# Two-layer modulated transformer with attention and a final RMS-normalised projection

A Trainium2 kernel in Tile, and a series of changes to it. Each change is traced through the code, then its result is given.

The last stage multiplies the attention output by `w_out` for two token blocks `tb` and four column chunks of 512, over 32 steps `k`. Each step is an `mm3` of three matmuls on the `h`, `l` halves of split operands. `evac` and `part` multiply a PSUM sum by the gate `gbc`, add it to the residual tile in `x2` and put the sum of squares in `ss`; `finish` forms the inverse root, scales the chunks and stores them. For the last chunk, the weights of `k` 20 to 31 are kept in `held`, since their `tb` 1 steps stand in the code after all `tb` 0 steps. Tile orders the engines by data dependencies, and a tile waits for a free slot of its tag.

## The inputs

The reference program's inputs, by name, type and shape:

~~~text
x: float32 [1, 256, 2048]
c: float32 [1, 2048]
ctx: float32 [1, 256, 2048]
c_ctx: float32 [2048]
norm_g: float32 [2, 2048]
ada_w: float32 [2, 2048, 6144]
ada_b: float32 [2, 6144]
w_out: float32 [2, 4096, 2048]
fnet_w_in: float32 [1, 2048, 8192]
fnet_w_mix: float32 [1, 16, 256, 256]
attn_w_in: float32 [1, 2048, 9216]
attn_sink: float32 [1, 64]
gmlp_w_in: float32 [0, 2048, 12288]
gmlp_w_s: float32 [0, 16, 128, 128]
gmlp_b_s: float32 [0, 16, 128]
gmlp_ln_g: float32 [0, 4096]
gmlp_ln_b: float32 [0, 4096]
final_g: float32 [2048]
~~~

## The kernel

This version passes the check below. Parts that the changes do not touch are left out, as marked.

~~~python
from contextlib import ExitStack, nullcontext
import numpy as np
import concourse.bass as bass
import concourse.tile as tile
from concourse import mybir
from concourse._compat import with_exitstack
from concourse.masks import make_identity
F32 = mybir.dt.float32
F32R = mybir.dt.float32r
AF = mybir.ActivationFunctionType
ALU = mybir.AluOpType
AX = mybir.AxisListType
P = 128
D = 2048
KT = D // P
DB = 4096
NB = DB // P
N = 256
G = 16
GD = 256
NE = 6
EPS = 1e-6
@with_exitstack
def tile_dit(ctx: ExitStack, tc: tile.TileContext, a: dict, out: bass.AP):
    nc = tc.nc
    V, S, PE, GP = nc.vector, nc.scalar, nc.tensor, nc.gpsimd
    const = ctx.enter_context(tc.tile_pool(name="const", bufs=1))
    rawp = ctx.enter_context(tc.tile_pool(name="raw", bufs=3))
    wsp = ctx.enter_context(tc.tile_pool(name="ws", bufs=6))
    actp = ctx.enter_context(tc.tile_pool(name="act", bufs=20))
    pp = ctx.enter_context(tc.tile_pool(name="ps", bufs=8, space=bass.MemoryType.PSUM))
    dram = ctx.enter_context(tc.tile_pool(name="dram", bufs=1, space=bass.MemoryType.DRAM))
    def psum():
        return pp.tile([P, 512], F32, tag="ps", name="ps")
    def raw(src, q=None):
        t = rawp.tile([P, D], F32, tag="raw", name="raw")
        n = src.shape[-1]
        last_dma[0] = (q or nc.sync).dma_start(t[:, :n], src).ins
        return t
    last_dma = [None]
    def act(dt=F32):
        return actp.tile([P, 512], dt, tag="act", name="act")
    def cload(name, shape, q=None, pool=const):
        t = pool.tile(shape, F32, tag=name, name=name)
        (q or nc.gpsimd).dma_start(t, a[name])
        return t
    def split(h, l, src):
        S.copy(h, src)
        V.tensor_tensor(l, src, h.bitcast(F32), op=ALU.subtract)
    def ws(name, dt=F32):
        return wsp.tile([P, 1024], dt, tag="ws", name=name)
    def half_split(t, i):
        h, l = ws("wh", F32R), ws("wl", F32R)
        cast[0] = S.copy(h, t[:, i * 1024 : (i + 1) * 1024]).ins
        V.tensor_tensor(l, t[:, i * 1024 : (i + 1) * 1024], h.bitcast(F32), op=ALU.subtract)
        return h, l
    cast = [None]
    def ws_split(t):
        return [half_split(t, i) for i in range(2)]
    def mm3(o, wh, wl, xh, xl, start, stop):
        PE.matmul(o, wh, xh, start=start, stop=False)
        PE.matmul(o, wh, xl, start=False, stop=False)
        return PE.matmul(o, wl, xh, start=False, stop=stop).ins
    epsd = const.tile([P, 1], F32, name="epsd")
    GP.memset(epsd, EPS)
    def root(r, v, t, src, bias=None, between=lambda: None):
        first = S.activation(t, src, AF.Sqrt, bias=epsd if bias is None else bias, scale=1.0 / D).ins
        vi = V.tensor_scalar(v, src, 1.0 / D, EPS if bias is None else bias, op0=ALU.mult, op1=ALU.add).ins
        with tc.issue_after(vi):
            between()
        V.reciprocal(r, t)
        V.tensor_tensor(t, r, r, op=ALU.mult)
        V.scalar_tensor_tensor(t, t, -0.5, v, op0=ALU.mult, op1=ALU.mult)
        return first, V.scalar_tensor_tensor(r, t, 1.5, r, op0=ALU.add, op1=ALU.mult).ins
    ident = const.tile([P, P], F32, name="ident")
    make_identity(nc, ident)
    ones = const.tile([P, 1], F32, name="ones")
    GP.memset(ones, 1.0)
    mhalf = const.tile([P, 4], F32, name="mhalf")
    GP.memset(mhalf, -0.5)
    def bcast_rows(r4, dst):
        o = psum()
        for t in range(4):
            PE.matmul(o[:, t * P : (t + 1) * P], r4[:, t : t + 1].broadcast_to([P, P]), ident, start=True, stop=True)
        S.copy(dst, o)
    gs0 = const.tile([P, KT, 2], F32, name="gs0")
    sh0 = const.tile([P, KT, 2], F32, name="sh0")
    gt0 = const.tile([P, KT, 2], F32, name="gt0")
    gs1 = const.tile([P, KT, 2], F32, name="gs1")
    sh1 = const.tile([P, KT, 2], F32, name="sh1")
    gt1 = const.tile([P, KT, 1], F32, name="gt1")
# ... lines 92 to 95 left out
    root_set = const.tile([P, 1], F32, name="root_set")
    S.activation(root_set, epsd, AF.Sqrt)
    sel = const.tile([P, 2], F32, name="sel")
    V.tensor_reduce(sel, ident.rearrange("p (c s) -> p s c", s=32)[:, 0:2, :], axis=AX.X, op=ALU.add)
    def load_uh(g, kh, ld=raw):
        v = ld(a["wu"][g, kh])[:, : 8 * 2 * 127].rearrange("p (k s c) -> p k s c", k=8, s=2)
        m = wsp.tile([P, 8, 127], F32, tag="ws", name="wm")
        V.tensor_tensor(m, v[:, :, 0, :], v[:, :, 1, :], op=ALU.subtract)
        V.tensor_tensor(v[:, :, 0, :], v[:, :, 0, :], v[:, :, 1, :], op=ALU.add)
        return v[:, :, 0, :], m
    def wf(name, dt=F32):
        return wfp.tile([P, 1024], dt, tag="wf", name=name)
    def split_uh(v, m, nms=("m", "p")):
        fl = {}
        for nm, t in [(nm, {"m": m, "p": v}[nm]) for nm in nms]:
            l, h = (wf(f"w{nm}{x}", F32R)[:, : 8 * 127].rearrange("p (k c) -> p k c", k=8) for x in "lh")
            split(h, l, t)
            fl[nm] = (h, l)
        return fl
    def raw_u(src):
        ucnt[0] += 1
        if ucnt[0] % 4:
            return raw(src)
        t = rawu.tile([P, D], F32, tag="rawu", name="rawu")
        nc.sync.dma_start(t[:, : src.shape[-1]], src)
        return t
    ucnt = [0]
    def load_u(g):
        return [split_uh(*f) for f in [load_uh(g, kh, raw_u) for kh in range(2)]]
    lay0 = ctx.enter_context(ExitStack())
    adap = lay0.enter_context(tc.tile_pool(name="ada", bufs=1))
    hxp = lay0.enter_context(tc.tile_pool(name="hx", bufs=14))
    c32 = adap.tile([P, KT, 32], F32, name="c32")
# ... lines 129 to 131 left out
    def hxt(dt=F32):
        return hxp.tile([P, 512], dt, tag="hx", name="hx")
    def h_tile(k):
        return hxt(F32R) if k in outer else act(F32R)
    r_bc = adap.tile([P, 512], F32, name="r_bc")
# ... lines 137 to 140 left out
    sx = sta.enter_context(tc.tile_pool(name="sx", reuse_waits="tile", bufs=1))
    zd = [dram.tile([P, 512], F32, name=f"zd{b}") for b in range(NE)]
    wu0 = []
    with tc.tile_pool(name="st", reuse_waits="tile", bufs=1, side="right") as st, ExitStack() as sts:
        dm = sx.tile([P, 2, N], F32, name="dm")
        ss = st.tile([P, 4, 4], F32, name="ss")
        rr = st.tile([P, 4], F32, name="rr")
        f0 = st.tile([P, KT, 2], F32, name="f0")
        sh16 = st.tile([P, KT, 2], F32, name="sh16")
# ... lines 150 to 152 left out
        def raw_st(src):
            n = ring[0] % ring[1]
            ring[0] += 1
            if n < 3:
                t = rawp.tile([P, D], F32, tag="raw", name="raw")
            elif n < 5:
                t = st.tile([P, D], F32, tag="raw2", name="raw2", bufs=2)
            else:
                t = r3[0].tile([P, D], F32, tag="raw3", name="raw3")
            load(t[:, : src.shape[-1]], src)
            return t
        def load(dst, src):
            with tc.issue_after(last_dma[0]) if last_dma[0] else nullcontext():
                last_dma[0] = nc.sync.dma_start(dst, src).ins
        extp = []
        def ext(dt=F32):
            return extp[0].tile([P, 512], dt, tag="ext", name="ext")
# ... lines 170 to 174 left out
        def ada_load(n):
            i, which, kg = strips[n]
            adat[n] = raw_st(a["awp"][which, i, kg])
        for t in range(4):
            xn.append(sx.tile([P, D], F32, tag="xn", name="xn", bufs=4))
# ... lines 180 to 186 left out
        def pinned():
            return tc.issue_after(pe_end[0]) if pe_end[0] else nullcontext()
        def square(t, n=2, b=0):
            w = 2048 // n
            for c, f in enumerate((S, V)):
                dump = wsp.tile([P, 1024], F32, tag="ws", name="dump")[:, 0:w]
                x = xn[t][:, (b + c) * w : (b + c + 1) * w]
                o = ss[:, t, b + c : b + c + 1]
                if f is S:
                    S.activation(dump, x, AF.Square, accum_out=o)
                else:
                    V.tensor_tensor_reduce(dump, x, x, 1.0, 0.0, ALU.mult, ALU.add, o)
        def norm(s, between=lambda: None, under=lambda: None):
            q = slice(2 * s, 2 * s + 2)
            s2 = st.tile([P, 2], F32, name=f"s2{s}")
            with tc.issue_after(rend[0]) if s else nullcontext():
                V.tensor_reduce(s2, ss[:, q, 0 : 2 if s else 4], axis=AX.X, op=ALU.add)
            v, r, t = (st.tile([P, 2], F32, name=f"r{n}{s}") for n in "vrt")
            chain = root(r, v, t, s2, None, between)[1]
            dh = sx.tile([P, 2, N], F32R, name=f"dh{s}")
            dl = sx.tile([P, 2, N], F32R, name=f"dl{s}")
# ... lines 208 to 217 left out
        def xsplit(t, c):
            h, l = (sx.tile([P, 512], F32R, tag=f"xs{j}", name=f"xs{j}", bufs=4) for j in range(2))
            split(h, l, xn[t][:, c * 512 : (c + 1) * 512])
            xs[t, c] = (h, l)
# ... lines 222 to 233 left out
        def turn_x(s, kps):
            o = {kp: psum() for kp in kps}
            for tt in range(2):
                for kp in kps:
                    for kk in range(2):
                        pe_end[0] = PE.transpose(o[kp][:, kk * N + tt * P : kk * N + (tt + 1) * P], xn[2 * s + tt][:, (2 * kp + kk) * P : (2 * kp + kk + 1) * P], ident).ins
            return o
        def copy_x(s, kp, o):
            xT[kp][s] = hxt() if kp < 4 else act()
            if kp % 2:
                S.copy(xT[kp][s], o)
            else:
                V.tensor_copy(xT[kp][s], o)
        def x_load(kp):
            t = xT[kp][1] = hxt()
            load(t.rearrange("p (k n) -> p k n", k=2), a["xT"][:, 2 * kp : 2 * kp + 2, N : 2 * N])
# ... lines 250 to 264 left out
        def rows_of(which):
            r = st.tile([P, 512], F32, tag="rows", name="rows")
            S.copy(r, oa.pop(which))
            return r
        def turn():
# ... lines 270 to 276 left out
            mod = st.tile([P, 4, 2], F32, tag="mod", name="mod")
# ... lines 278 to 284 left out
        def z_load(i):
            if i:
                t = [wf("wr"), wf("wr"), (ws if i == 2 else wf)("wr")]
            else:
                t = [sx.tile([P, D], F32, tag="xn", name="xn", bufs=4) for _ in range(2)]
# ... lines 290 to 294 left out
        def z_split(i, t):
            h, l = ((wf if i % 2 else ws)(n, F32R) for n in ("wh", "wl"))
            split(h, l, t)
            return h, l
# ... lines 299 to 311 left out
        def z_x(k):
            h, l = (ext(F32R), ext(F32R)) if k else (hxt(F32R), hxt(F32R))
            for s in range(2):
                q = slice(s * N, (s + 1) * N)
                t = xT[k // 2][s][:, (k % 2) * N : (k % 2 + 1) * N]
                V.scalar_tensor_tensor(t, t, gs0[:, k, s : s + 1], r_bc[:, q], op0=ALU.mult, op1=ALU.mult)
                S.activation(h[:, q], t, AF.Identity, bias=sh0[:, k, s : s + 1])
                z_l[k] = V.scalar_tensor_tensor(l[:, q], t, sh0[:, k, s : s + 1], h[:, q].bitcast(F32), op0=ALU.add, op1=ALU.subtract).ins
            zx[k] = (h, l)
        def z_step(k, bs=range(NE)):
            if not zo:
                zo.extend(psum() for _ in range(NE))
            with pinned():
                for b in bs:
                    pe_end[0] = mm3(zo[b], *zw[k][b], *zx[k], k == 0, k == KT - 1)
            if NE - 1 in bs:
                zx.pop(k)
# ... lines 329 to 408 left out
        wfp = us.enter_context(tc.tile_pool(name="wfp", reuse_waits="tile", bufs=8))
        extp.append(sts.enter_context(tc.tile_pool(name="extp", reuse_waits="tile", bufs=10, side="right")))
        r3.append(sts.enter_context(tc.tile_pool(name="raw3", reuse_waits="tile", bufs=1, side="right")))
        ub = us.enter_context(tc.tile_pool(name="ub", reuse_waits="tile", bufs=1))
        ch = ub.tile([P, 4, P], F32R, name="ch")
        cl = ub.tile([P, 4, P], F32R, name="cl")
        ring[:] = 0, 6
        for i in range(4):
            for j in range(4):
# ... lines 418 to 436 left out
                if i == 2 and j == 2:
                    cst = wsp.tile([P, 4, P], F32, tag="ws", name="cst")
# ... lines 439 to 450 left out
    uc = us.enter_context(tc.tile_pool(name="uc", reuse_waits="tile", bufs=2, side="right"))
    mk = cload("mk", [96, G], pool=adap)
    wsr = wsp.tile([P, 512], F32, tag="ws", name="wsr")
# ... lines 454 to 459 left out
    ua = us.enter_context(tc.tile_pool(name="ua", reuse_waits="tile", bufs=2))
    def load_m(g):
        m = uc.tile([P, 2, GD], F32, tag="m", name="m", bufs=1) if g else wsp.tile([P, 2, GD], F32, tag="ws", name="m")
        (nc.scalar if g else nc.gpsimd).dma_start(m, a["wm"][g])
        mt = wsp.tile([P, 2, GD], F32, tag="ws", name="mt")
        lr = uc.tile([P, 2, GD], F32R, tag="ml", name="ml")
        mh = uc.tile([P, 2, GD], F32R, tag="mh", name="mh")
# ... lines 467 to 477 left out
        pqh = ua.tile([P, 512], F32R, tag="pqh", name="pqh")
        pql = ua.tile([P, 512], F32R, tag="pql", name="pql")
        split(pqh, pql, o)
        sp = ua.tile([96, GD], F32R, tag="sp", name="sp")
# ... lines 482 to 485 left out
    fd = [dram.tile([P, 512], F32, name=f"fd{b}") for b in range(NB)]
    rawu = us.enter_context(tc.tile_pool(name="rawu", reuse_waits="tile", bufs=1))
    up = us.enter_context(tc.tile_pool(name="up", reuse_waits="tile", bufs=2))
    asp = up.tile([96, 2, 130], F32R, name="asp", bufs=1)
    for g in range(G):
        w = load_u(g) if g else wu0
        if g == 0:
            am = []
            for i in range(2):
                mh = up.tile([P, 2, P], F32R, name=f"mh{i}", bufs=1)
                ml = up.tile([P, 2, P], F32R, name=f"ml{i}", bufs=1)
# ... lines 497 to 503 left out
        def part(xs, ks=range(KT)):
            for nm, c0, c1 in xs:
                if nm not in oa:
                    oa[nm] = psum()[0:127, 0 : 2 * (c1 - c0)].rearrange("p (s j) -> p s j", s=2)
            for k in ks:
                for nm, c0, c1 in xs:
                    wh, wl = w[k // 8][nm]
                    h, l = hx[k]
                    mm3(oa[nm], wh[:, k % 8, :], wl[:, k % 8, :], h[:, :, c0:c1], l[:, :, c0:c1], k == 0, k == KT - 1)
# ... lines 513 to 517 left out
        if g == 0:
# ... lines 519 to 522 left out
            osl = up.tile([32, 2, 130], F32, name="osl", bufs=1)
            S.copy(osl, o2[32:64])
            osp = up.tile([32, 2, 130], F32, name="osp", bufs=1)
# ... lines 526 to 537 left out
        ph = up.tile([127, 2, 130], F32R, tag="aph", name="aph")
        pl = up.tile([127, 2, 130], F32R, tag="apl", name="apl")
        split(ph, pl, oa["p"])
        def mix(g=g, mh=mh, ml=ml, ph=ph, pl=pl, pqh=pqh, pql=pql, sp=sp):
            for db in range(2):
# ... lines 543 to 551 left out
                gsb = up.tile([P, 2, P], F32, tag="gsb", name="gsb")
                S.copy(gsb, gv)
                ft = up.tile([P, 2, N], F32, tag="ft", name="ft")
# ... lines 555 to 561 left out
    def ada_done(i):
        layer, which, dst = ((0, 2, gt0), (1, 1, gs1), (1, 0, sh1), (1, 2, gt1))[i]
        ns = dst.shape[-1]
        V.tensor_tensor(dst, acc[:, i, 0, :, 0:ns], acc[:, i, 1, :, 0:ns], op=ALU.add)
        V.tensor_tensor(dst, dst, adab[:, layer, which, :, 0:ns], op=ALU.add)
        if (layer, which) == (1, 1):
            V.scalar_tensor_tensor(dst, dst, 1.0, ng[:, 1], op0=ALU.add, op1=ALU.mult)
    def ada_jobs():
        for pieces in ((0,), (1, 2, 3)):
            for kh in range(2):
                cb = adat.tile([P, 2, 1024], F32, tag="cb", name="cb")
# ... lines 573 to 589 left out
    adat = lay0.enter_context(tc.tile_pool(name="adat", bufs=1))
    junk = adat.tile([P, 1024], F32, name="junk")
    acc = adat.tile([P, 4, 2, KT, 2], F32, name="acc")
    with tc.tile_pool(name="yp", reuse_waits="tile", bufs=32) as ypool:
        ys = []
        for b in range(NB):
            y = ypool.tile([P, 512], F32, tag="y", name="y")
# ... lines 597 to 610 left out
        with tc.tile_pool(name="zp", reuse_waits="tile", bufs=2) as zp:
            def z_out(b, o):
                y = ys[b]
                z = zp.tile([P, 512], F32, tag="z", name="z")
# ... lines 615 to 621 left out
            for kg in range(4):
                wr = rawp.tile([P, D], F32, tag="raw", name="raw")
# ... lines 624 to 641 left out
            for b in range(NE):
                z = zp.tile([P, 512], F32, tag="z", name="z")
# ... lines 644 to 658 left out
        def y_split0(i):
            for j in range(2):
                h, l = hxt(F32R), hxt(F32R)
                split(h, l, ys[i % 16 * 2 + j])
                yy[i, j] = (h, l)
# ... lines 664 to 686 left out
        for i in range(32):
# ... lines 688 to 700 left out
            if i == 31:
                kv_raw = raw(a["wkv"][0])
                kv_h = wsp.tile([P, 1024], F32R, tag="ws", name="wh")
                kv_l = wsp.tile([P, 1024], F32R, tag="ws", name="wl")
# ... lines 705 to 713 left out
    x1d = dram.tile([2, P, D], F32, name="x1d")
    gated = dram.tile([1, D], F32, name="gated")
    vd = dram.tile([8, 32, 16, 64], F32, name="vd")
    def x1_turn(tb, c):
        o = psum()
        for j in range(4):
            p_end[0] = PE.transpose(o[:, j * P : (j + 1) * P], x1[c * 4 + j][:, tb * P : (tb + 1) * P], ident).ins
        turned.append((tb, c, o))
    def x1_out(tb, c, o, pool=None):
        t = pool.tile([P, 512], F32, tag="xo", name="xo", bufs=4) if pool else act()
        S.copy(t, o)
        nc.scalar.dma_start(x1d[tb, :, c * 512 : (c + 1) * 512], t)
# ... lines 726 to 728 left out
    gr = const.tile([KT, P], F32, name="gr")
# ... lines 730 to 740 left out
    for i in (1, 0):
        for t in range(4):
            with tc.issue_after(p_end[0]):
                p_end[0] = PE.matmul(o[:, t * 64 : (t + 1) * 64], sqs[i][:, t * P : (t + 1) * P], ones[:, 0:1].broadcast_to([P, 64]), start=i == 1 and t == 0, stop=i == 0 and t == 3).ins
    qr, qv, qt = (const.tile([P, 4], F32, name=f"q{n}") for n in "rvt")
    with tc.issue_after(add_end[0]):
# ... lines 747 to 752 left out
    with tc.issue_after(p_end[0]):
        for tb in range(2):
            x1_turn(tb, 2)
    r_bc1 = act()
    rows1 = []
    for s in range(2):
        o = psum()[:, 0:N]
        for t in range(2):
            with tc.issue_after(p_end[0]):
                p_end[0] = PE.matmul(o[:, t * P : (t + 1) * P], qr[:, 2 * s + t : 2 * s + t + 1].broadcast_to([P, P]), ident, start=True, stop=True).ins
        spread = S.copy(r_bc1[:, s * N : (s + 1) * N], o).ins
        rows1.append(o)
# ... lines 765 to 768 left out
    l1c = ctx.enter_context(tc.tile_pool(name="l1c", reuse_waits="tile", bufs=1))
# ... lines 770 to 772 left out
    nsink = l1c.tile([P, 64], F32, name="nsink")
    V.tensor_scalar(nsink, sink, -1.0, None, op0=ALU.mult)
    def roped(dst, src, tb, pool, tag="rt", eng=V):
        t2 = pool.tile([P, 512], F32, tag=tag, name="rt")
# ... lines 777 to 784 left out
    with tc.tile_pool(name="h1", reuse_waits="tile", bufs=16) as h1p:
        hx1 = []
        kT = []
        with tc.tile_pool(name="kvp", reuse_waits="tile", bufs=2) as kvp:
            hc1 = []
            for k in range(KT):
                hx = h1p.tile([P, 512], F32R, tag="h1", name="h1")
                hc = kvp.tile([P, 512], F32R, tag="h1c", name="h1c", bufs=16)
                t = kvp.tile([P, 512], F32, tag="ht", name="ht")
                for s, h in ((0, hx), (1, hc)):
                    q = slice(s * N, (s + 1) * N)
                    V.scalar_tensor_tensor(t[:, q], x1[k][:, q], gs1[:, k, s : s + 1], r_bc1[:, q] if k else rows1[s], op0=ALU.mult, op1=ALU.mult)
                    hx_act = S.activation(h[:, 0:N], t[:, q], AF.Identity, bias=sh1[:, k, s : s + 1]).ins
# ... lines 798 to 806 left out
            for kg in range(8):
                w = [(kv_h, kv_l)] if kg == 0 else ws_split(raw(a["wkv"][kg]))
                for j in range(2):
                    k = kg * 2 + j
                    if k == 1:
                        with tc.issue_after(hx_first[0]), tc.issue_after(hx_first[1]):
                            w.append(half_split(kv_raw, 1))
                    wh, wl = w[j]
                    for tb in range(4):
                        h = (hx1, hc1)[tb // 2][k]
                        c = (tb % 2) * P
                        for kv in range(2):
                            q = slice(kv * 512, (kv + 1) * 512)
                            mm3(o[tb][kv], h[:, c : c + P], h[:, N + c : N + c + P], wh[:, q], wl[:, q], k == 0, k == KT - 1)
            kr = []
            for tb in range(4):
                t = kvp.tile([P, 512], F32, tag="v", name="v", bufs=4)
# ... lines 824 to 826 left out
                t = kvp.tile([P, 512], F32, tag="kr", name="kr", bufs=4)
# ... lines 828 to 832 left out
            for hp in range(4):
                o = psum()
                for tb in range(4):
                    PE.transpose(o[:, tb * P : (tb + 1) * P], kr[tb][:, hp * P : (hp + 1) * P], ident)
                t = act()
                S.copy(t, o)
                kT.append(t)
        y1 = []
        raw1, fin = [None], []
        oA, curw, kg1, yh = [], [None], [0], []
        with tc.tile_pool(name="ye", reuse_waits="tile", bufs=6) as yep, ExitStack() as ats:
            at = ats.enter_context(tc.tile_pool(name="at", reuse_waits="tile", bufs=2))
# ... lines 845 to 847 left out
            def w1_next():
                n = kg1[0]
                kg1[0] += 1
                if n % 2 == 0:
                    raw1[0] = raw(a["wo1a"][n // 2])
                return half_split(raw1[0], n % 2)
            def y_split(k):
                if k < 6:
                    t = yep.tile([P, 512], F32R, tag='ye', name='ye')
                elif k < 14 or 26 <= k < 28:
                    t = act(F32R)
                else:
                    t = (h1p if k < 26 else fin[0]).tile([P, 512], F32R, tag="h1" if k < 26 else "ys", name="ys", bufs=16 if k < 26 else 6)
                split(t[:, 0:N], t[:, N : 2 * N], y1[k // 2][:, (k % 2) * N : (k % 2 + 1) * N])
                yh.append(t)
            def o1_step(k, os_, wh, wl):
                while len(yh) <= min(k + 2, NB - 1) and (len(yh) < 28 or fin):
                    y_split(len(yh))
                for tb in range(2):
                    mm3(os_[tb], yh[k][:, tb * P : (tb + 1) * P], yh[k][:, N + tb * P : N + (tb + 1) * P], wh, wl, k == 0, k == NB - 1)
            now, posts, rests, turns = [-1], [], [], {}
            def prep_kk(hk):
                kkh = at.tile([P, 512], F32R, tag="kkh", name="kkh")
                kkl = at.tile([P, 512], F32R, tag="kkl", name="kkl")
# ... lines 872 to 876 left out
                for c in (0, 64):
                    (GP if hk else V).tensor_tensor(kkl[c : c + 64, :], src, kkh[b : b + 64, :].bitcast(F32), op=ALU.subtract)
                kk[hk] = (kkh, kkl)
            def finish_q(hk, oq):
                qr = []
                for tb in range(2):
                    t = act()
                    if hk == 0:
                        roped(t, oq[tb], tb, actp, "act")
                    else:
                        t0 = act()
                        S.copy(t0, oq[tb])
                        roped(t, t0, tb, actp, "act", GP)
                    qr.append(t)
                if now[0] < 0:
# ... lines 892 to 898 left out
            def q_turn(p2, qr):
                o = psum()
                for pr in range(2):
                    for tb in range(2):
                        c = (p2 * 2 + pr) * P
                        PE.transpose(o[:, (pr * 2 + tb) * P : (pr * 2 + tb + 1) * P], qr[tb][:, c : c + P], ident)
                return o
            def q_cast(hk, p2, o):
                qa = at.tile([P, 512], F32R, tag="qa", name="qa")
                qb = at.tile([P, 512], F32R, tag="qb", name="qb")
                S.copy(qa[0:64, :], o[0:64, :])
                S.copy(qb[64:128, :], o[64:128, :])
                def low():
                    V.tensor_tensor(qa[64:128, :], o[0:64, :], qa[0:64, :].bitcast(F32), op=ALU.subtract)
                    V.tensor_tensor(qb[0:64, :], o[64:128, :], qb[64:128, :].bitcast(F32), op=ALU.subtract)
                qq[hk, p2] = (qa, qb)
                second(low)
            def units():
# ... lines 917 to 923 left out
                for kind, n in order:
                    if kind == "q":
                        oq = []
                        for kg in range(4):
                            for i in range(2):
                                yield kind, n, kg * 2 + i, oq
                    elif kind == "o":
                        yield kind, n, 0, None
                    else:
# ... lines 933 to 951 left out
            def w_cast(n):
                if n >= len(ulist) or n in ready:
                    return
                kind, b, i, _ = ulist[n]
# ... lines 956 to 960 left out
                else:
# ... lines 962 to 964 left out
                    t, i = raws1[src], i % 2
                h = ws("wh", F32R)
                cast[0] = S.copy(h, t[:, i * 1024 : (i + 1) * 1024]).ins
                ready[n] = [h, None, t[:, i * 1024 : (i + 1) * 1024]]
            def w_low(n):
                if n < len(ulist) and ready[n][1] is None:
                    ready[n][1] = ws("wl", F32R)
                    V.tensor_tensor(ready[n][1], ready[n][2], ready[n][0].bitcast(F32), op=ALU.subtract)
            def w_prep(n):
                w_cast(n)
                w_low(n)
            def second(f):
                if now[0] < 0:
                    f()
                else:
                    rests.append((now[0], f))
            def post(f):
                if now[0] < 0:
                    f()
                else:
                    posts.append((now[0] + 1, f))
            def emit_unit():
# ... lines 987 to 993 left out
                if kind == "o":
                    if n == 0 and i == 0:
                        oA.extend([psum(), psum()])
                    for i in range(2):
                        o1_step(n * 2 + i, oA, *(t[:, i * 512 : (i + 1) * 512] for t in w))
                    return
                wh, wl = w
                if kind == "q":
                    if i == 0:
                        o += [psum(), psum()]
                    for j in range(2):
                        k = i * 2 + j
                        q = slice(j * 512, (j + 1) * 512)
                        for tb in range(2):
                            mm3(o[tb], hx1[k][:, tb * P : (tb + 1) * P], hx1[k][:, N + tb * P : N + (tb + 1) * P], wh[:, q], wl[:, q], k == 0, k == KT - 1)
                    if i == 7:
                        post(lambda: finish_q(n, o))
                else:
                    if i == 0:
                        o.append(psum())
                    for k in range(i * 8, i * 8 + 8):
                        q = slice((k % 8) * P, (k % 8 + 1) * P)
                        for part in (0, 1) if k < KT - 1 else (1, 0):
                            if part == 0:
                                PE.matmul(o[0], wh[:, q], hx1[k], start=k == 0, stop=k == KT - 1)
                            else:
                                PE.matmul(o[0][:, 0:N], wl[:, q], hx1[k][:, 0:N], start=False, stop=False)
                    if i == 1:
                        post(lambda: finish_z(n, o[0]))
            def finish_z(n, o):
                if n % 4 == 0:
                    szs[n // 4] = at.tile([P, 4, N], F32, tag="th", name="th", bufs=1)
                th = szs[n // 4][:, n % 4, :]
                zs = at.tile([P, N], F32, tag="zs", name="zs", bufs=3)
                S.copy(zs, o[:, N : 2 * N])
                def total():
                    V.tensor_tensor(zs, o[:, 0:N], zs, op=ALU.add)
                    S.activation(th, zs, AF.Tanh, scale=0.5)
                    rests.append((now[0] + 1, lambda: V.scalar_tensor_tensor(th, th, 1.0, zs, op0=ALU.add, op1=ALU.mult)))
                second(total)
            pts, hds = {}, {}
            def s_mm(i):
# ... lines 1036 to 1040 left out
                for tb in range(2):
                    o = psum()
                    st = q2[:, (pr * 2 + tb) * P : (pr * 2 + tb + 1) * P]
                    PE.matmul(o, st, kkh, start=True, stop=False)
                    PE.matmul(o, st, kkl, start=False, stop=True)
                    so.append(o)
                hds[i] = so
            def s_max(i):
                so = hds[i]
                mx = at.tile([P, 2], F32, tag="mx", name="mx")
                for tb in range(2):
                    V.tensor_tensor_reduce(so[tb], so[tb], mask[:, tb, :], -0.125, nsink[:, i : i + 1], ALU.add, ALU.min, mx[:, tb : tb + 1])
                hds[i] = mx, so
            def s_exp(i):
                mx, so = hds[i]
                pt = at.tile([P, 2, 512], F32, tag="p", name="p")
                sm = at.tile([P, 2], F32, tag="sm", name="sm")
                es = at.tile([P, 2], F32, tag="es", name="es")
                for tb in range(2):
                    S.activation(pt[:, tb, :], so[tb], AF.Exp, bias=mx[:, tb : tb + 1], scale=-1.0, accum_out=sm[:, tb : tb + 1])
                S.activation(es, mx, AF.Exp, bias=sink[:, i : i + 1])
                hds[i] = pt, sm, es
            def s_norm(i):
                pt, sm, es = hds.pop(i)
                V.tensor_tensor(sm, sm, es, op=ALU.add)
                V.reciprocal(sm, sm)
                for tb in range(2):
                    S.activation(pt[:, tb, :], pt[:, tb, :], AF.Copy, scale=sm[:, tb : tb + 1])
                pts[i] = pt
            pall = at.tile([P, 2, 16, 4, 2, 32], F32, tag="pall", name="pall", bufs=1)
            vrep = [None]
            def load_v(hk):
                vrep[0] = at.tile([P, 16, 64], F32, tag="vr", name="vr", bufs=1)
                for b in range(4):
                    nc.gpsimd.dma_start(vrep[0][b * 32 : b * 32 + 32], vd[hk])
            def x_turn(i):
                V.transpose(pall[:, i % 2, :, i // 2 % 4].rearrange("p b t i -> p t b i"), pts.pop(i).rearrange("p t (b j) -> p t b j", j=32))
            def stage_o(oo, half):
                for b in range(half * 8, half * 8 + 8):
                    for hh in range(2):
                        for g in range(4):
                            q = slice(g * 32, g * 32 + 32)
                            PE.matmul(oo[g][hh * 64 : hh * 64 + 64, 0:N], vrep[0][q, b, :], pall[q, hh, b].rearrange("p k t i -> p (k t i)"), start=b == 0, stop=b == 15)
            def emit_y(hk, oo):
                th = szs.pop(hk)
                for p2 in range(2):
                    y1.append(act())
                    for g in range(4):
                        dst, z = (x.rearrange("p k (t g i) -> p k t g i", t=2, g=4)[:, :, :, g, :] for x in (y1[-1].rearrange("p (k n) -> p k n", k=2), th[:, p2 * 2 : p2 * 2 + 2]))
                        src = oo[g][:, p2 * P : (p2 + 1) * P].rearrange("p (k t i) -> p k t i", k=2, t=2)
                        V.scalar_tensor_tensor(dst, src, 0.5, z, op0=ALU.mult, op1=ALU.mult)
# ... lines 1092 to 1099 left out
            def run(jobs):
                for p in [p for p in jobs if p[0] <= now[0]]:
                    jobs.remove(p)
                    p[1]()
            early = (16, 24, 32, 40, 48, 56)
            share = (1, 2, 2, 2, 2, 2, 2, 2)
            with tc.manual_schedule(engines=engines):
# ... lines 1107 to 1113 left out
                for i in range(64):
                    now[0], m = i, share[i % 8] + (i > 61 or i == 2)
                    oo = None
                    s_max(i)
# ... lines 1118 to 1127 left out
                    run(rests)
                    if i % 8 == 0 and i:
                        oo = [psum() for _ in range(4)]
                        stage_o(oo, 0)
# ... lines 1132 to 1138 left out
                    if i in early:
                        while len(yh) < 2 * early.index(i) + 2:
                            y_split(len(yh))
                    for _ in range(m - 1):
                        w_low(pos[0] + 2)
# ... lines 1144 to 1155 left out
            with tc.tile_pool(name="fin", reuse_waits="tile", bufs=1) as fp:
                fin.append(fp)
                gbc = fp.tile([P, D], F32, name="gbc")
                nc.gpsimd.dma_start(gbc, gated.broadcast_to([P, D]))
                x2 = []
                for tb in range(2):
                    x2.append([act() for _ in range(4)])
                    for c in range(4):
                        nc.gpsimd.dma_start(x2[tb][c], x1d[tb, :, c * 512 : (c + 1) * 512])
                fg = fp.tile([P, D], F32, name="fg")
                nc.gpsimd.dma_start(fg, a["fg"].broadcast_to([P, D]))
                ss = fp.tile([P, 10], F32, name="ss")
                def evac(tb, cb, o):
                    q, t, x = slice(cb * 512, (cb + 1) * 512), act(), x2[tb][cb]
                    V.tensor_tensor(t, o, gbc[:, q], op=ALU.mult)
                    V.tensor_tensor(x, x, t, op=ALU.add)
                    S.activation(t, x, AF.Square, accum_out=ss[:, tb * 4 + cb : tb * 4 + cb + 1])
                    GP.tensor_tensor(x, x, fg[:, q], op=ALU.mult)
                def part(tb, j, o):
                    q, t, x = slice(1536 + j * 256, 1792 + j * 256), act()[:, 0:256], x2[tb][3][:, j * 256 : (j + 1) * 256]
                    V.tensor_tensor(t, o, gbc[:, q], op=ALU.mult)
                    V.tensor_tensor(x, x, t, op=ALU.add)
                    S.activation(t, x, AF.Square, accum_out=ss[:, 8 + j : 9 + j])
                def known(tb, w, src, b):
                    t = fp.tile([P, 1], F32, tag=f"kn{w}{tb}", name="kn")
                    if w > 1:
                        V.tensor_reduce(t, src, axis=AX.X, op=ALU.add)
                        src = t
                    u = fp.tile([P, 1], F32, tag=f"ku{w}{tb}", name="ku")
                    V.tensor_scalar(u, src, 1.0 / D, b, op0=ALU.mult, op1=ALU.add)
                    return u
                for k in range(28, NB, 2):
                    w = w1_next()
                    for i in range(2):
# ... lines 1190 to 1193 left out
                for kg in range(16):
                    w = ws_split(raw(a["wo1b"][kg]))
                    for j in range(2):
                        k = kg * 2 + j
                        wh, wl = w[j]
                        for tb in range(2):
                            for c in range(2):
                                q = slice(c * 512, (c + 1) * 512)
                                mm3(o[tb][c], yh[k][:, tb * P : (tb + 1) * P], yh[k][:, N + tb * P : N + (tb + 1) * P], wh[:, q], wl[:, q], k == 0, k == NB - 1)
                for tb in range(2):
                    for c in range(2):
                        evac(tb, 1 + c, o[tb][c])
                o = [psum() for _ in range(2)]
                def step(k, tb, wh, wl, q=slice(0, 512)):
                    mm3(o[tb][:, q], yh[k][:, tb * P : (tb + 1) * P], yh[k][:, N + tb * P : N + (tb + 1) * P], wh[:, q], wl[:, q], k == 0, k == (NB - 1, NB - 5)[tb])
                def finish(tb, col, base):
                    r, v, t = (fp.tile([P, 1], F32, name=f"f{n}{tb}") for n in "rvt")
                    root(r, v, t, ss[:, col : col + 1], base)
                    if tb:
                        scale(0, first[0], (0, 1, 3))
                        scale(1, r, (2, 0, 3, 1))
                    else:
                        scale(0, r, (2,))
                        first.append(r)
                first = []
                def scale(tb, r, cs):
                    for c in cs:
                        t = x2[tb][c]
                        if c == 3 and tb:
                            V.scalar_tensor_tensor(t, t, r, fg[:, c * 512 : (c + 1) * 512], op0=ALU.mult, op1=ALU.mult)
                        elif c == 2 or tb and c == 1:
                            V.tensor_scalar(t, t, r, None, op0=ALU.mult)
                        else:
                            S.activation(t, t, AF.Copy, scale=r)
                        (nc.scalar if tb and c == 1 else nc.sync).dma_start(out[tb * P : (tb + 1) * P, c * 512 : (c + 1) * 512], t)
                held = []
                for kg in range(8):
                    t = raw(a["wo1c"][kg])
                    if kg < 5:
                        w = [(h[:, q], l[:, q]) for h, l in ws_split(t) for q in (slice(0, 512), slice(512, 1024))]
                    else:
                        w = []
                        for i in range(2):
                            if kg * 2 + i < 13:
                                for j in range(2):
                                    h, l = act(F32R), act(F32R)
                                    split(h, l, t[:, (i * 2 + j) * 512 : (i * 2 + j + 1) * 512])
                                    w.append((h, l))
                            else:
                                h, l = half_split(t, i)
                                w += [(h[:, q], l[:, q]) for q in (slice(0, 512), slice(512, 1024))]
                    for j in range(4):
                        step(kg * 4 + j, 0, *w[j])
                        if kg < 5:
                            step(kg * 4 + j, 1, *w[j])
                        else:
                            held.append((kg * 4 + j, w[j]))
                evac(0, 3, o[0])
                base = [known(tb, 3, ss[:, tb * 4 : tb * 4 + 3], EPS) for tb in range(2)]
                S.activation(ss[:, 9:10], epsd, AF.Sqrt)
                finish(0, 3, base[0])
                for k, w in held[:-4]:
                    step(k, 1, *w)
                t, x = act(), x2[1][3]
                V.tensor_tensor(t, o[1], gbc[:, 1536:2048], op=ALU.mult)
                V.tensor_tensor(x, x, t, op=ALU.add)
                for j in range(2):
                    oh = psum()[:, 0:256]
                    for i, (k, (wh, wl)) in enumerate(held[-4:]):
                        q = slice(j * 256, (j + 1) * 256)
                        mm3(oh, yh[k][:, P : 2 * P], yh[k][:, N + P : 2 * N], wh[:, q], wl[:, q], i == 0, i == 3)
                    part(1, j, oh)
                    if j == 0:
                        last = known(1, 1, ss[:, 8:9], base[1][:, 0:1])
                finish(1, 9, last)
def _perm():
    j = np.arange(N)
    return np.where(j <= 128, j, 384 - j)
def _tables():
# ... lines 1273 to 1291 left out
    an = (pos[:, :, None] * inv[None, None, :]).astype(f64)
    cs = np.stack([np.cos(an), np.cos(an)], 2).reshape(N, 64)
    sn = np.stack([-np.sin(an), np.sin(an)], 2).reshape(N, 64)
    t["rope"] = np.stack([cs, sn]).reshape(2, 2, P, 64).transpose(2, 0, 1, 3)
    q0, q1 = tok[:P], tok[P:]
    mask = np.zeros((P, 2, 512), f64)
# ... lines 1298 to 1302 left out
def _layout(i):
# ... lines 1304 to 1307 left out
    xp = np.concatenate([x[perm], ctx[perm]], 0)
    m["x2"] = xp
    m["xT"] = ac(xp.T.reshape(KT, P, 512).transpose(1, 0, 2))
    feat = lambda v: v.reshape(v.shape[:-1] + (-1, P))
    m["cc"] = ac(np.stack([i["c"][0].reshape(KT, P), i["c_ctx"].reshape(KT, P)], -1).transpose(1, 0, 2))
    b = i["ada_b"].reshape(2, 3, KT, P).transpose(3, 0, 1, 2)
# ... lines 1314 to 1328 left out
    m["wz0"] = ac(wf[:, DB : DB + 512].reshape(4, 4, P, 512).transpose(0, 2, 1, 3).reshape(4, P, D))
    m["wz"] = ac(wf[:, DB + 512 :].reshape(KT, P, NB - 4, P).transpose(2, 1, 0, 3).reshape(NB - 4, P, D))
    wo = i["w_out"][0]
    m["wo0"] = ac(wo.reshape(16, 2, P, 2, 1024).transpose(3, 0, 2, 1, 4).reshape(2, 16, P, D))
# ... lines 1333 to 1337 left out
    m["wq"] = ac(wa[:, :DB].reshape(4, 4, P, 8, 512).transpose(3, 0, 2, 1, 4).reshape(8, 4, P, D))
    m["wz1"] = ac(wa[:, DB + 1024 :].reshape(KT, P, NB, P).transpose(2, 1, 0, 3).reshape(NB, P, D))
    w1 = i["w_out"][1]
    for nm, c0, kn, cn in (("wo1a", 0, 4, 512), ("wo1b", 512, 2, 1024), ("wo1c", 1536, 4, 512)):
        m[nm] = ac(w1[:, c0 : c0 + cn].reshape(NB // kn, kn, P, cn).transpose(0, 2, 1, 3).reshape(NB // kn, P, D))
    m["sink"] = ac(np.broadcast_to(i["attn_sink"][0], (P, 64)))
    m["fg"] = ac(i["final_g"].reshape(1, D))
    return m
_OUT = (N, D)
def kernel(**inputs):
# ... lines 1348 to 1352 left out
    aps = {k: nc.dram_tensor(f"in_{k}", v.shape, F32, kind="ExternalInput").ap() for k, v in arrays.items()}
    out = nc.dram_tensor("out_0", _OUT, F32, kind="ExternalOutput").ap()
    with tile.TileContext(nc, schedule_with_timeline_sim=True) as tc:
        tile_dit(tc, aps, out)
    r = run_bass_kernel_spmd(nc, [{f"in_{k}": v for k, v in arrays.items()}], core_ids=[0])
    return r.results[0]["out_0"][np.argsort(_perm())][None]
~~~

## The check

Each version is built for the chip and then run in the instruction-level simulator with its race detector on. The run must end, and the outputs must be finite and agree with the reference within bounds. A version can fail by a data race (a PSUM bank conflict among them), a semaphore race, a deadlock, NaN or inf, wrong values, a read of memory that it has not written, or a refusal by the build. The simulator fills memory that was never written with NaN and refuses most reads of bytes that still belong to an earlier tile. Tile gives a tile its slot at its first write; tiles of one tag take their slots in the order in which the code first writes them, while other ready work may be reordered; a deadlock over slots is found when the kernel is built.

## Change 1, to the kernel above

~~~diff
--- before.py
+++ after.py
@@ -1165,17 +1165,22 @@
                 fg = fp.tile([P, D], F32, name="fg")
                 nc.gpsimd.dma_start(fg, a["fg"].broadcast_to([P, D]))
                 ss = fp.tile([P, 10], F32, name="ss")
+                def add(x, o, q):
+                    V.tensor_tensor(o, o, gbc[:, q], op=ALU.mult)
+                    V.tensor_tensor(x, x, o, op=ALU.add)
+                def square(x, n):
+                    dump = fp.tile([P, 512], F32, tag="dump", name="dump", bufs=2)
+                    S.activation(dump[:, 0 : x.shape[-1]], x, AF.Square, accum_out=ss[:, n : n + 1])
                 def evac(tb, cb, o):
-                    q, t, x = slice(cb * 512, (cb + 1) * 512), act(), x2[tb][cb]
-                    V.tensor_tensor(t, o, gbc[:, q], op=ALU.mult)
-                    V.tensor_tensor(x, x, t, op=ALU.add)
-                    S.activation(t, x, AF.Square, accum_out=ss[:, tb * 4 + cb : tb * 4 + cb + 1])
-                    GP.tensor_tensor(x, x, fg[:, q], op=ALU.mult)
+                    q, x = slice(cb * 512, (cb + 1) * 512), x2[tb][cb]
+                    add(x, o, q)
+                    square(x, tb * 4 + cb)
+                    if cb < 3:
+                        GP.tensor_tensor(x, x, fg[:, q], op=ALU.mult)
                 def part(tb, j, o):
-                    q, t, x = slice(1536 + j * 256, 1792 + j * 256), act()[:, 0:256], x2[tb][3][:, j * 256 : (j + 1) * 256]
-                    V.tensor_tensor(t, o, gbc[:, q], op=ALU.mult)
-                    V.tensor_tensor(x, x, t, op=ALU.add)
-                    S.activation(t, x, AF.Square, accum_out=ss[:, 8 + j : 9 + j])
+                    x = x2[tb][3][:, j * 256 : (j + 1) * 256]
+                    add(x, o, slice(1536 + j * 256, 1792 + j * 256))
+                    square(x, 8 + j)
                 def known(tb, w, src, b):
                     t = fp.tile([P, 1], F32, tag=f"kn{w}{tb}", name="kn")
                     if w > 1:
@@ -1205,23 +1210,15 @@
                         evac(tb, 1 + c, o[tb][c])
                 o = [psum() for _ in range(2)]
                 def step(k, tb, wh, wl, q=slice(0, 512)):
-                    mm3(o[tb][:, q], yh[k][:, tb * P : (tb + 1) * P], yh[k][:, N + tb * P : N + (tb + 1) * P], wh[:, q], wl[:, q], k == 0, k == (NB - 1, NB - 5)[tb])
+                    return mm3(o[tb][:, q], yh[k][:, tb * P : (tb + 1) * P], yh[k][:, N + tb * P : N + (tb + 1) * P], wh[:, q], wl[:, q], k == 0, k == (NB - 1, NB - 5)[tb])
                 def finish(tb, col, base):
                     r, v, t = (fp.tile([P, 1], F32, name=f"f{n}{tb}") for n in "rvt")
                     root(r, v, t, ss[:, col : col + 1], base)
-                    if tb:
-                        scale(0, first[0], (0, 1, 3))
-                        scale(1, r, (2, 0, 3, 1))
-                    else:
-                        scale(0, r, (2,))
-                        first.append(r)
-                first = []
-                def scale(tb, r, cs):
-                    for c in cs:
+                    for c in (2, 0, 3, 1):
                         t = x2[tb][c]
-                        if c == 3 and tb:
+                        if c == 3:
                             V.scalar_tensor_tensor(t, t, r, fg[:, c * 512 : (c + 1) * 512], op0=ALU.mult, op1=ALU.mult)
-                        elif c == 2 or tb and c == 1:
+                        elif c == 2:
                             V.tensor_scalar(t, t, r, None, op0=ALU.mult)
                         else:
                             S.activation(t, t, AF.Copy, scale=r)
@@ -1236,14 +1233,14 @@
                         for i in range(2):
                             if kg * 2 + i < 13:
                                 for j in range(2):
-                                    h, l = act(F32R), act(F32R)
+                                    h, l = (fp.tile([P, 512], F32R, tag="hw", name="hw", bufs=12) for _ in range(2))
                                     split(h, l, t[:, (i * 2 + j) * 512 : (i * 2 + j + 1) * 512])
                                     w.append((h, l))
                             else:
                                 h, l = half_split(t, i)
                                 w += [(h[:, q], l[:, q]) for q in (slice(0, 512), slice(512, 1024))]
                     for j in range(4):
-                        step(kg * 4 + j, 0, *w[j])
+                        tb0_end = step(kg * 4 + j, 0, *w[j])
                         if kg < 5:
                             step(kg * 4 + j, 1, *w[j])
                         else:
~~~

The change forms the gated product in place in PSUM, moves the square dumps and the late `h`, `l` weights from `act()` to `fp` tags, and makes `finish` scale all four chunks of its own `tb`. Two things are to be checked: whether the twelve `hw` slots cover every such tile live until its `tb` 1 step, and whether `x2[0][3]` is multiplied by `fg` exactly once.

The test `kg * 2 + i < 13` is true for 10, 11 and 12, so three halves each make two pairs `h`, `l`: 12 tiles of tag "hw" against `bufs=12`. The other three halves of `kg` 6 and 7 make six tiles of tag "ws" against `bufs=6`. Earlier "ws" weights are freed by the steps of `kg` 0 to 4, which need none of the late tiles. No "hw" tile waits for a slot, and each pair keeps its bytes from `split` to its `tb` 1 step.

`evac(0, 3, o[0])` runs `add` and `square`, and `if cb < 3:` skips the `GP` multiply. `finish(0, 3, base[0])` reaches `c == 3` and multiplies `x2[0][3]` by `r` and by `fg` in one `V.scalar_tensor_tensor`. That is one factor of `fg`, applied after `square` has read the chunk, since `r` comes from `ss[:, 3:4]`.

`add` writes its fp32 product into `o` with a single PSUM input, which the Trainium skill's PSUM page allows VectorE.

Verdict: it passes the check.

Result: the version passed the check.

## Change 2, on top of change 1

~~~diff
--- before.py
+++ after.py
@@ -1169,7 +1169,7 @@
                     V.tensor_tensor(o, o, gbc[:, q], op=ALU.mult)
                     V.tensor_tensor(x, x, o, op=ALU.add)
                 def square(x, n):
-                    dump = fp.tile([P, 512], F32, tag="dump", name="dump", bufs=2)
+                    dump = act()
                     S.activation(dump[:, 0 : x.shape[-1]], x, AF.Square, accum_out=ss[:, n : n + 1])
                 def evac(tb, cb, o):
                     q, x = slice(cb * 512, (cb + 1) * 512), x2[tb][cb]
@@ -1233,7 +1233,7 @@
                         for i in range(2):
                             if kg * 2 + i < 13:
                                 for j in range(2):
-                                    h, l = (fp.tile([P, 512], F32R, tag="hw", name="hw", bufs=12) for _ in range(2))
+                                    h, l = act(F32R), act(F32R)
                                     split(h, l, t[:, (i * 2 + j) * 512 : (i * 2 + j + 1) * 512])
                                     w.append((h, l))
                             else:
@@ -1249,16 +1249,16 @@
                 base = [known(tb, 3, ss[:, tb * 4 : tb * 4 + 3], EPS) for tb in range(2)]
                 S.activation(ss[:, 9:10], epsd, AF.Sqrt)
                 finish(0, 3, base[0])
-                for k, w in held[:-4]:
-                    step(k, 1, *w)
-                t, x = act(), x2[1][3]
-                V.tensor_tensor(t, o[1], gbc[:, 1536:2048], op=ALU.mult)
-                V.tensor_tensor(x, x, t, op=ALU.add)
+                with tc.issue_after(tb0_end):
+                    for k, w in held[:-4]:
+                        held_end = step(k, 1, *w)
+                add(x2[1][3], o[1], slice(1536, 2048))
                 for j in range(2):
                     oh = psum()[:, 0:256]
-                    for i, (k, (wh, wl)) in enumerate(held[-4:]):
-                        q = slice(j * 256, (j + 1) * 256)
-                        mm3(oh, yh[k][:, P : 2 * P], yh[k][:, N + P : 2 * N], wh[:, q], wl[:, q], i == 0, i == 3)
+                    with tc.issue_after(held_end):
+                        for i, (k, (wh, wl)) in enumerate(held[-4:]):
+                            q = slice(j * 256, (j + 1) * 256)
+                            held_end = mm3(oh, yh[k][:, P : 2 * P], yh[k][:, N + P : 2 * N], wh[:, q], wl[:, q], i == 0, i == 3)
                     part(1, j, oh)
                     if j == 0:
                         last = known(1, 1, ss[:, 8:9], base[1][:, 0:1])
~~~

The change returns the dumps and late weights to `act()`, puts the `held` matmuls behind `tb0_end` and `held_end` with `tc.issue_after`, and uses `add` on `o[1]`. Two things are to be checked: whether the twenty `act` slots hold every tile that must stay live until `tb0_end` issues, and whether each `issue_after` edge points to a matmul that can issue without the instructions behind it.

`x2` holds eight `act` slots: its chunks are released only after `finish`, and `finish(0, 3, base[0])` needs the whole of `o[0]`. `y_split` also puts `yh[26]` and `yh[27]` in `act`, and `step(k, 1, *w)` reads both. `yh[6]` to `yh[13]` are free after `kg` 3. Ten of twenty slots remain for 12 late weights: eight for `k` 20 to 23 and four for 24 and 25. `k` 20 to 24 take all ten, so `h` of `k` 25 finds no slot.

`tb0_end` is the last matmul of the `tb` 0 step of `k` 31, which accumulates into `o[0]` after the step of `k` 25. The `tb` 1 steps of `k` 20 to 27 now stand behind it.

The circle closes. `h` of `k` 25 waits for a weight of `k` 20 to 24 to be freed; those wait for their `tb` 1 steps; those wait for `tb0_end`; `tb0_end` waits for the `tb` 0 step of `k` 25, which waits for that `h`. The edges on `held_end` are never reached.

Verdict: it deadlocks.

Result: the version deadlocked.

~~~text
DeadlockException: Deadlock detected!
Tile act_16640 (needed by I-16642, InstTensorCopy from kernel.py::48) is waiting for a slot of tag 'act' (without tag= or offset=, a tile's tag is its name) of pool 'act' (bufs=20); all of that tag's slots are held by act_15609, act_15618, act_15789, act_15790, act_15791, act_15792, act_15797, act_15798, act_15799, act_15800, act_16606, act_16607, act_16610, act_16611, act_16614, act_16615, act_16618, act_16619, act_16636, act_16637.
If the tiles on a line above must be live at the same time, raise bufs= for their tag or give some of them another tag.
  line 1352, in kernel: with tile.TileContext(nc, schedule_with_timeline_sim=True) as tc:
~~~

## Change 3, on top of change 1

~~~diff
--- before.py
+++ after.py
@@ -1249,16 +1249,16 @@
                 base = [known(tb, 3, ss[:, tb * 4 : tb * 4 + 3], EPS) for tb in range(2)]
                 S.activation(ss[:, 9:10], epsd, AF.Sqrt)
                 finish(0, 3, base[0])
-                for k, w in held[:-4]:
-                    step(k, 1, *w)
-                t, x = act(), x2[1][3]
-                V.tensor_tensor(t, o[1], gbc[:, 1536:2048], op=ALU.mult)
-                V.tensor_tensor(x, x, t, op=ALU.add)
+                with tc.issue_after(tb0_end):
+                    for k, w in held[:-4]:
+                        held_end = step(k, 1, *w)
+                add(x2[1][3], o[1], slice(1536, 2048))
                 for j in range(2):
                     oh = psum()[:, 0:256]
-                    for i, (k, (wh, wl)) in enumerate(held[-4:]):
-                        q = slice(j * 256, (j + 1) * 256)
-                        mm3(oh, yh[k][:, P : 2 * P], yh[k][:, N + P : 2 * N], wh[:, q], wl[:, q], i == 0, i == 3)
+                    if True:
+                        for i, (k, (wh, wl)) in enumerate(held[-4:]):
+                            q = slice(j * 256, (j + 1) * 256)
+                            held_end = mm3(oh, yh[k][:, P : 2 * P], yh[k][:, N + P : 2 * N], wh[:, q], wl[:, q], i == 0, i == 3)
                     part(1, j, oh)
                     if j == 0:
                         last = known(1, 1, ss[:, 8:9], base[1][:, 0:1])
~~~

The change puts the `held[:-4]` matmuls behind `tb0_end` with `tc.issue_after`, leaves the last four steps without such an edge, and replaces the final multiply and add on `o[1]` by `add`. Two things are to be checked: whether the `hw` and `ws` slots hold all `held` weights until `tb0_end` issues, and whether each `oh` group is complete before `part` reads and overwrites it.

`tb0_end` is the last matmul of the `tb` 0 step of `k` 31, so all weights of `k` 20 to 31 must be written before it. `k` 20 to 25 make 12 "hw" tiles for 12 slots. `k` 26 to 31 are three halves from `half_split`, six "ws" tiles for six slots. The "ws" tiles of `kg` 4 are freed by its own steps for both `tb`, which carry no `tc.issue_after` edge. Every weight can be live at once, so `tb0_end` issues and the `held[:-4]` steps follow it.

Each `oh` takes 12 matmuls, four `mm3` with start at `i == 0` and stop at `i == 3`. `part` then reads `oh` in `V.tensor_tensor(o, o, gbc[:, q], op=ALU.mult)`, and Tile makes that read wait for those matmuls. A `psum()` tile is 512 fp32, one 2 KiB bank, so a start in `oh` clears no written-bits of `o[1]`, whichever group issues first.

`o[1]` stops at `k` 27, the last of `held[:-4]`, before `add` reads it. `part` updates the halves of `x2[1][3]` after that `add`.

Verdict: it passes the check.

Result: the version passed the check.

## Change 4, to the kernel above

~~~diff
--- before.py
+++ after.py
@@ -1205,23 +1205,15 @@
                         evac(tb, 1 + c, o[tb][c])
                 o = [psum() for _ in range(2)]
                 def step(k, tb, wh, wl, q=slice(0, 512)):
-                    mm3(o[tb][:, q], yh[k][:, tb * P : (tb + 1) * P], yh[k][:, N + tb * P : N + (tb + 1) * P], wh[:, q], wl[:, q], k == 0, k == (NB - 1, NB - 5)[tb])
+                    return mm3(o[tb][:, q], yh[k][:, tb * P : (tb + 1) * P], yh[k][:, N + tb * P : N + (tb + 1) * P], wh[:, q], wl[:, q], k == 0, k == (NB - 1, NB - 5)[tb])
                 def finish(tb, col, base):
                     r, v, t = (fp.tile([P, 1], F32, name=f"f{n}{tb}") for n in "rvt")
                     root(r, v, t, ss[:, col : col + 1], base)
-                    if tb:
-                        scale(0, first[0], (0, 1, 3))
-                        scale(1, r, (2, 0, 3, 1))
-                    else:
-                        scale(0, r, (2,))
-                        first.append(r)
-                first = []
-                def scale(tb, r, cs):
-                    for c in cs:
+                    for c in (2, 0, 3, 1):
                         t = x2[tb][c]
-                        if c == 3 and tb:
+                        if c == 3:
                             V.scalar_tensor_tensor(t, t, r, fg[:, c * 512 : (c + 1) * 512], op0=ALU.mult, op1=ALU.mult)
-                        elif c == 2 or tb and c == 1:
+                        elif c == 2:
                             V.tensor_scalar(t, t, r, None, op0=ALU.mult)
                         else:
                             S.activation(t, t, AF.Copy, scale=r)
@@ -1243,7 +1235,7 @@
                                 h, l = half_split(t, i)
                                 w += [(h[:, q], l[:, q]) for q in (slice(0, 512), slice(512, 1024))]
                     for j in range(4):
-                        step(kg * 4 + j, 0, *w[j])
+                        tb0_end = step(kg * 4 + j, 0, *w[j])
                         if kg < 5:
                             step(kg * 4 + j, 1, *w[j])
                         else:
~~~

The change drops `scale` and `first`, so that `finish` scales and stores all four chunks of its own `tb`, and makes `step` return its last matmul, kept as `tb0_end`. Two things are to be checked: whether each chunk of `x2[0]` and `x2[1]` is multiplied by `fg` exactly once across `evac` and `finish`, and whether each chunk's square is taken before `finish` scales it in place.

`evac` ends with `GP.tensor_tensor(x, x, fg[:, q], op=ALU.mult)` for every `cb`, so `evac(0, 3, o[0])` multiplies `x2[0][3]` by `fg[:, 1536:2048]`. `finish(0, 3, base[0])` then walks `(2, 0, 3, 1)`, and its branch `if c == 3:` does not look at `tb`. `V.scalar_tensor_tensor` multiplies the same chunk by `r` and by the same columns of `fg` again.

The other chunks come out with one factor. `x2[1][3]` goes through `part`, which has no `GP` multiply, and meets `fg` once in `finish(1, 9, last)`. Chunks 0 to 2 take the `V.tensor_scalar` or `S.activation` branch, neither of which reads `fg`.

In `evac` the `AF.Square` activation reads `x` before the `GP` line overwrites it, and Tile keeps that order; `finish` needs `r`, which derives from `ss[:, 3:4]` in `finish(0, 3, base[0])` and from `ss[:, 9:10]` in `finish(1, 9, last)`. The norm is therefore right. Rows 0 to 127 of `out`, columns 1536 to 2047, are stored with `fg` squared, which is wrong wherever `fg` is not 0 or 1.

Verdict: it gives wrong values.

Result: the version gave wrong values.

~~~text
output 0 (1, 256, 2048): relative error 6.456e-01 (under 2e-2 is asked for); farthest at (0, 90, 2007): -60.80628204345703 for -21.07735824584961
~~~

## Change 5, on top of change 1

~~~diff
--- before.py
+++ after.py
@@ -1210,15 +1210,23 @@
                         evac(tb, 1 + c, o[tb][c])
                 o = [psum() for _ in range(2)]
                 def step(k, tb, wh, wl, q=slice(0, 512)):
-                    return mm3(o[tb][:, q], yh[k][:, tb * P : (tb + 1) * P], yh[k][:, N + tb * P : N + (tb + 1) * P], wh[:, q], wl[:, q], k == 0, k == (NB - 1, NB - 5)[tb])
+                    mm3(o[tb][:, q], yh[k][:, tb * P : (tb + 1) * P], yh[k][:, N + tb * P : N + (tb + 1) * P], wh[:, q], wl[:, q], k == 0, k == (NB - 1, NB - 5)[tb])
                 def finish(tb, col, base):
                     r, v, t = (fp.tile([P, 1], F32, name=f"f{n}{tb}") for n in "rvt")
                     root(r, v, t, ss[:, col : col + 1], base)
-                    for c in (2, 0, 3, 1):
+                    if tb:
+                        scale(0, first[0], (0, 1, 3))
+                        scale(1, r, (2, 0, 3, 1))
+                    else:
+                        scale(0, r, (2,))
+                        first.append(r)
+                first = []
+                def scale(tb, r, cs):
+                    for c in cs:
                         t = x2[tb][c]
-                        if c == 3:
+                        if c == 3 and tb:
                             V.scalar_tensor_tensor(t, t, r, fg[:, c * 512 : (c + 1) * 512], op0=ALU.mult, op1=ALU.mult)
-                        elif c == 2:
+                        elif c == 2 or tb and c == 1:
                             V.tensor_scalar(t, t, r, None, op0=ALU.mult)
                         else:
                             S.activation(t, t, AF.Copy, scale=r)
@@ -1233,14 +1241,14 @@
                         for i in range(2):
                             if kg * 2 + i < 13:
                                 for j in range(2):
-                                    h, l = (fp.tile([P, 512], F32R, tag="hw", name="hw", bufs=12) for _ in range(2))
+                                    h, l = act(F32R), act(F32R)
                                     split(h, l, t[:, (i * 2 + j) * 512 : (i * 2 + j + 1) * 512])
                                     w.append((h, l))
                             else:
                                 h, l = half_split(t, i)
                                 w += [(h[:, q], l[:, q]) for q in (slice(0, 512), slice(512, 1024))]
                     for j in range(4):
-                        tb0_end = step(kg * 4 + j, 0, *w[j])
+                        step(kg * 4 + j, 0, *w[j])
                         if kg < 5:
                             step(kg * 4 + j, 1, *w[j])
                         else:
~~~

The change restores `scale` and `first`, so that most of `tb` 0 is scaled in the second `finish`, returns the late weights to `act()`, and drops `tb0_end`. Two things are to be checked: whether the twenty `act` slots allow the late `h`, `l` tiles to be written while `x2` and `yh` are live, and whether `evac` and `scale` together apply `fg` exactly once to each chunk.

`x2` holds eight `act` slots and `yh[26]`, `yh[27]` hold two, which leaves ten for the 12 late weights of `k` 20 to 25. `h` of `k` 25 has to wait for one slot. The `tb` 1 step of `k` 20 needs only `o[1]`, `yh[20]` and its own pair, and it carries no edge to the `tb` 0 step of `k` 25. It is ready work that Tile may issue ahead of the blocked step, and it frees two slots. The slots therefore suffice.

`evac(0, 3, o[0])` has `cb` equal to 3, so `if cb < 3:` skips the `GP` multiply by `fg`. The chunk `x2[0][3]` is next touched by `scale(0, first[0], (0, 1, 3))`. There `c == 3 and tb` is false because `tb` is 0, and `c == 2 or tb and c == 1` is false too.

The chunk falls to `S.activation(t, t, AF.Copy, scale=r)` and is stored. `fg` is applied to it zero times, while `x2[1][3]` gets it once in `scale(1, r, (2, 0, 3, 1))`. Rows 0 to 127, columns 1536 to 2047, leave without the gain.

Verdict: it gives wrong values.

Result: the version gave wrong values.

~~~text
output 0 (1, 256, 2048): relative error 2.285e-01 (under 2e-2 is asked for); farthest at (0, 41, 1958): 7.544713497161865 for 21.469552993774414
~~~
